# Two-stream transformer blocks with attention, gated feed-forward layers and product-key experts

A Trainium2 kernel in Tile, and a series of changes to it. Each change is traced through the code, then its result is given.

Chain `M` carries the token stream `x` through feed-forward, attention and expert layers, while chain `B` carries the context stream `cx`; each chain has its own tags, SBUF pools and PSUM slots. Most weights are loaded into `raw`, split by ScalarE and VectorE into a rounded part `H` and a remainder `L`, and multiplied on TensorE with three matmuls per product. Attention computes scores in PSUM, exponentials on ScalarE into `Pt`, transposes on TensorE through PSUM into `sb`, and output matmuls into `po`. The context expert layer gathers rows by indirect DMA from GPSIMD, and VectorE reduces and accumulates them. Dependencies between tiles are tracked by the framework, which adds the semaphore waits and gives each tile a slot of its tag at its first write.

## The inputs

The reference program's inputs, by name, type and shape:

~~~text
x: float32 [1, 256, 1024]
norm_g: float32 [2, 3, 1024]
ffn_w_gate: float32 [2, 2, 1024, 2752]
ffn_w_up: float32 [2, 2, 1024, 2752]
ffn_w_down: float32 [2, 2, 2752, 1024]
ev_w_in: float32 [1, 1024, 1792]
ev_w_out: float32 [1, 1024, 1024]
ev_conv_w: float32 [1, 31, 512]
ev_conv_b: float32 [1, 512]
ev_ln_g: float32 [1, 512]
ev_ln_b: float32 [1, 512]
ev_q_norm_g: float32 [1, 64]
ev_k_norm_g: float32 [1, 64]
ev_sinks: float32 [1, 8]
od_w_in: float32 [1, 1024, 2048]
od_w_out: float32 [1, 1024, 1024]
od_q_norm_g: float32 [1, 64]
od_k_norm_g: float32 [1, 64]
od_pool_w: float32 [1, 4, 128, 128]
od_pool_scale: float32 [1, 512]
c_2: float32 [1, 1024]
ctx_2: float32 [1, 256, 1024]
c_ctx_2: float32 [1024]
w_mod_2: float32 [2, 1024, 6144]
b_mod_2: float32 [2, 6144]
norm1_g_2: float32 [2, 1024]
norm2_g_2: float32 [2, 1024]
w_in_even_2: float32 [1, 1024, 3072]
w_out_even_2: float32 [1, 1024, 1024]
na_rpb_2: float32 [1, 8, 15, 31]
diff_lambda_2: float32 [1, 4, 64]
diff_subln_g_2: float32 [1, 128]
w_in_odd_2: float32 [1, 1024, 1536]
w_out_odd_2: float32 [1, 1024, 1024]
swa_sink_2: float32 [1, 16]
peer_wq_2: float32 [2, 1024, 2048]
peer_keys_2: float32 [2, 8, 2, 128, 128]
peer_u_2: float32 [2, 16384, 1024]
peer_v_2: float32 [2, 16384, 1024]
final_g_2: float32 [1024]
~~~

## The kernel

This version passes the check below. Parts that the changes do not touch are left out, as marked.

~~~python
import numpy as np
import concourse.bass as bass
import concourse.tile as tile
from concourse import mybir
F = mybir.dt.float32
R = mybir.dt.float32r
I32 = mybir.dt.int32
U32 = mybir.dt.uint32
AF = mybir.ActivationFunctionType
OP = mybir.AluOpType
AX = mybir.AxisListType
PSUM = bass.MemoryType.PSUM
D, S, P, KD = 1024, 256, 128, 8
FF = 2752
FT = (FF + P - 1) // P
EPS = 1e-6
NEG = -1e30
BIG = 3e38
LAM0 = 0.8 - 0.6
NE = 16384
RING0, RING1 = 32, 64
BG = 1000000
ROWS = 2
def _pm(v):
    v = np.asarray(v)
    return np.moveaxis(v.reshape(-1, P), -1, 0)
def _mt(w):
    k, n = w.shape
    return w.reshape(k // P, P, n // P, P).transpose(1, 2, 0, 3).reshape(P, -1)
def _rt(w):
    k, n = w.shape
    return w.reshape(k // P, P, n).transpose(1, 0, 2).reshape(P, -1)
def _pair_cols(w, nh):
    k = w.shape[0]
    return w.reshape(k, 2, nh // 2, 64).transpose(0, 2, 1, 3).reshape(k, nh * 64)
def _gqa_cols(w):
    k = w.shape[0]
    return w.reshape(k, 2, 2, 4, 64).transpose(0, 1, 3, 2, 4).reshape(k, 1024)
VEC = {}
def _vecs(i):
    cols, at = [], 0
    def put(name, a):
        nonlocal at
        a = np.ascontiguousarray(a).reshape(P, -1)
        VEC[name] = (at, a.shape[1])
        at += a.shape[1]
        cols.append(a)
# ... lines 48 to 62 left out
CON = {}
def _consts():
    cols, at = [], 0
    def put(name, a):
        nonlocal at
        a = np.asarray(a, np.float32).reshape(P, -1)
        CON[name] = (at, a.shape[1])
        at += a.shape[1]
        cols.append(a)
# ... lines 72 to 92 left out
    put("iota16", np.tile(np.arange(16), (P, 1)))
    put("iota", np.tile(p, (P, 1)))
    return np.concatenate(cols, axis=1)
MSK = ("ev", "odm", "odc", "win")
# ... lines 97 to 116 left out
def prep(i):
# ... lines 118 to 132 left out
    a["gu"] = np.concatenate([body, tail], axis=2).reshape(4 * P, -1)
    a["dn"] = i["ffn_w_down"].reshape(4 * FF, D)
    w = i["ev_w_in"][0]
    a["evw"] = _mt(np.concatenate([w[:, :1024], _pair_cols(w[:, 1024:1536], 8), w[:, 1536:]], axis=1))
    w = i["ev_w_out"][0]
    a["evo"] = _mt(np.concatenate([w[:512], w[512:].reshape(2, 4, 64, D).transpose(1, 0, 2, 3).reshape(512, D)]))
    w = i["od_w_in"][0]
    a["odw"] = np.concatenate([_mt(w[:, :1024]), _rt(w[:, 1024:1536]), _mt(w[:, 1536:])], axis=1)
    a["odo"] = _mt(i["od_w_out"][0])
    a["plw"] = i["od_pool_w"][0].transpose(1, 0, 2).reshape(P, -1)
    w = i["w_in_even_2"][0]
    a["e2w"] = np.concatenate([_mt(w[:, :1024]), _rt(w[:, 1024:1536]), _mt(w[:, 1536:2560]), _rt(w[:, 2560:])], axis=1)
    a["e2o"] = _mt(i["w_out_even_2"][0])
    w = i["w_in_odd_2"][0]
    a["o2w"] = np.concatenate([_mt(_gqa_cols(w[:, :1024])), _mt(w[:, 1024:1280]), _rt(w[:, 1280:])], axis=1)
    a["o2o"] = _mt(_gqa_cols(i["w_out_odd_2"][0].T).T)
    a["wmod"] = i["w_mod_2"].reshape(2 * D, 6 * D)
    a["wq"] = np.concatenate([_mt(x) for x in i["peer_wq_2"]])
    k = i["peer_keys_2"]
    a["keys"] = k.reshape(2, 16, P, P).transpose(0, 3, 1, 2).reshape(2 * P, -1)
    a["pu"] = i["peer_u_2"][0]
    a["ut"] = i["peer_u_2"].reshape(2, P, P, KD, P).transpose(0, 4, 2, 3, 1).reshape(2 * P, -1)
    a["pv"] = i["peer_v_2"].reshape(2 * NE, D)
    return {n: np.ascontiguousarray(x) for n, x in a.items()}
class Chain:
    def __init__(self, name, ppool, ps, dma):
        self.name, self.ppool, self.ps, self.dma = name, ppool, ps, dma
        self.cls = {}
    def use(self, pool, **bufs):
        for c, n in bufs.items():
            self.cls[c.strip("_")] = (pool, n)
        return self
class Kern:
    def __init__(self, tc, ap, out, dbg=None):
        self.tc, self.nc, self.ap, self.out, self.dbg = tc, tc.nc, ap, out, dbg or {}
        self.n = 0
    def nm(self, s):
        self.n += 1
        return f"{s}{self.n}"
    def tap(self, name, ap):
        if name in self.dbg:
            self.nc.sync.dma_start(self.dbg[name], ap)
    def const(self, shape, dt=F, name=None):
        return self.cpool.tile(shape, dt, name=name or self.nm("c"))
    def t(self, ch, cls, shape, dt=F):
        n = int(np.prod(shape[1:]))
        lim = {"8": 2048, "4": 1024, "2": 512, "1": 256, "u": 288, "s": 16, "r": 1024, "k": 1024, "x": 1024, "g": 128, "H": 1024, "L": 1024, "a": 256}[cls]
        assert n <= lim, (cls, shape)
        pool, bufs = ch.cls[cls]
        tl = pool.tile([P, lim], dt, name=self.nm(ch.name + cls), tag=ch.name + cls, bufs=bufs)
        v = tl[:, :n]
        if len(shape) == 3:
            v = v.rearrange("p (a b) -> p a b", a=shape[1])
        elif len(shape) == 4:
            v = v.rearrange("p (a b c) -> p a b c", a=shape[1], b=shape[2])
        return v
    def t8(self, ch, dt=F):
        if "8" in ch.cls:
            v = self.t(ch, "8", [P, KD, S], dt)
            return [v[:, k, :] for k in range(KD)]
        v = [self.t(ch, "4", [P, 4, S], dt) for _ in range(2)]
        return [v[k // 4][:, k % 4, :] for k in range(KD)]
    def p(self, ch, n=512):
        tl = ch.ppool.tile([P, 512], F, name=self.nm(ch.name + "p"), tag=ch.name + "p", bufs=ch.ps)
        return tl[:, :n]
    def vec(self, name, i=0, n=1):
        at, _ = VEC[name]
        return self.vt[:, at + i:at + i + n]
    def con(self, name):
        at, n = CON[name]
        return self.ct[:, at:at + n]
    def wt(self, ch, src, rows=P):
        nc = self.nc
        n = src.shape[-1]
        raw = self.t(ch, "r", [P, 1024])
        L = self.t(ch, "L", [P, 1024], R)
        H = self.t(ch, "H", [P, 1024], R)
        f = raw[:rows, :n]
        ch.dma.dma_start(f, src)
        nc.scalar.copy(H[:rows, :n], f)
        nc.vector.tensor_tensor(out=L[:rows, :n], in0=f, in1=H[:rows, :n].bitcast(F), op=OP.subtract)
        return H, L
    def mm3(self, out, w, x, first=True, last=True, skip=False):
        (wh, wl), (xh, xl) = w, x
        mm = self.nc.tensor.matmul
        mm(out, wh, xh, start=first, stop=False, skip_group_check=skip)
        mm(out, wh, xl, start=False, stop=False, skip_group_check=skip)
        mm(out, wl, xh, start=False, stop=last, skip_group_check=skip)
    def split(self, src, H, L, eng=None):
        self.nc.scalar.copy(H, src)
        self.nc.vector.tensor_tensor(out=L, in0=src, in1=H.bitcast(F), op=OP.subtract)
    def mtiles(self, ch, w, ms, x, evac, col0=0, kd=KD):
        xH, xL = x
        ms = list(ms)
        for i in range(0, len(ms), 2):
            grp = ms[i:i + 2]
            ps = self.p(ch)
            for j, m in enumerate(grp):
                c = col0 + m * kd * P
                H, L = self.wt(ch, w[:, c:c + kd * P])
                o = ps[:, j * S:(j + 1) * S]
                for k in range(kd):
                    sl = slice(k * P, (k + 1) * P)
                    self.mm3(o, (H[:, sl], L[:, sl]), (xH[k], xL[k]), k == 0, k == kd - 1)
            for j, m in enumerate(grp):
                evac(m, ps[:, j * S:(j + 1) * S])
    def rtiles(self, ch, w, col0, n, x, evac):
# ... lines 240 to 242 left out
        for i in range(KD // per):
            c = col0 + i * 1024
            H, L = self.wt(ch, w[:, c:c + 1024])
# ... lines 246 to 267 left out
    def sumsq(self, ch, srcs, w):
        ps = self.p(ch, S)
        for i, s in enumerate(srcs):
            q = self.t(ch, "1", [P, S])
            self.nc.scalar.activation(q, s, AF.Square)
            self.nc.tensor.matmul(ps, w, q, start=i == 0, stop=i == len(srcs) - 1)
        return ps
    def norm(self, ch, x, a, sh=None, keep=False):
        nc = self.nc
        r = self.rstd(ch, self.sumsq(ch, [x[:, k, :] for k in range(KD)], self.con("ones")), 1.0 / D)
        H, L = self.t8(ch, R), self.t8(ch, R)
        h = self.t8(ch) if keep else None
        for k in range(KD):
            t = h[k] if keep else self.t(ch, "1", [P, S])
            nc.vector.scalar_tensor_tensor(out=t, in0=x[:, k, :], scalar=a[:, k:k + 1], in1=r, op0=OP.mult, op1=OP.mult)
            if sh is not None:
                nc.scalar.activation(t, t, AF.Identity, bias=sh[:, k:k + 1])
            self.split(t, H[k], L[k])
        return (H, L, h) if keep else (H, L)
    def axpy(self, x, ps, s):
        self.nc.vector.scalar_tensor_tensor(out=x, in0=ps, scalar=s, in1=x, op0=OP.mult, op1=OP.add)
    def ffn(self, ch, x, fi, a):
        nc = self.nc
        hH, hL = self.norm(ch, x, a)
        acc = [self.p(ch) for _ in range(4)]
        gu, dn = self.ap["gu"], self.ap["dn"]
        pend = None
        def down(m, rows, gH, gL):
            H, L = self.wt(ch, dn[fi * FF + m * P:fi * FF + m * P + rows, :], rows)
            for j in range(KD):
                o = acc[j // 2][:, (j % 2) * S:(j % 2 + 1) * S]
                sl = slice(j * P, (j + 1) * P)
                self.mm3(o, (H[:rows, sl], L[:rows, sl]), (gH[:rows], gL[:rows]),
                         m == 0 and j % 2 == 0, m == FT - 1 and j % 2 == 1, skip=True)
        for m in range(FT):
            rows = min(P, FF - m * P)
            ps = self.p(ch)
            for g in range(2):
                c = m * 2 * KD * P + g * KD * rows
                H, L = self.wt(ch, gu[fi * P:(fi + 1) * P, c:c + KD * rows])
                for k in range(KD):
                    sl = slice(k * rows, (k + 1) * rows)
                    self.mm3(ps[:rows, g * S:(g + 1) * S], (H[:, sl], L[:, sl]), (hH[k], hL[k]),
                             k == 0, k == KD - 1)
            t = self.t(ch, "1", [P, S])
            nc.scalar.activation(t[:rows], ps[:rows, :S], AF.Silu)
            nc.vector.tensor_tensor(out=t[:rows], in0=ps[:rows, S:], in1=t[:rows], op=OP.mult)
            gH = self.t(ch, "1", [P, S], R)
            gL = self.t(ch, "1", [P, S], R)
            self.split(t[:rows], gH[:rows], gL[:rows])
            if pend:
                down(*pend)
            pend = (m, rows, gH, gL)
        down(*pend)
        for j in range(KD):
            self.axpy(x[:, j, :], acc[j // 2][:, (j % 2) * S:(j % 2 + 1) * S], 0.5)
    def probs(self, ch, q, segs, sink=None, mult=None, causal=False, norm=True):
        nc = self.nc
        ns = len(segs)
        cls = "2" if ns == 1 else "4"
        Pt = self.t(ch, cls, [P, 2, ns * S])
        nm = self.t(ch, "s", [P, 2])
        l = self.t(ch, "s", [P, 4])
        for qt in range(2):
            n = P if causal and qt == 0 else S
            ps = self.p(ch)
            for i, (k, m) in enumerate(segs):
                nc.tensor.matmul(ps[:, i * S:i * S + n], q[:, qt * P:(qt + 1) * P], k[:, :n], start=True, stop=True)
            init = sink if sink is not None else BIG
            b = nm[:, qt:qt + 1]
            sm = {}
            for i, (k, m) in enumerate(segs):
                o = ps[:, i * S:i * S + n]
                if m is None:
                    assert sink is None or i
                    if init is BIG:
                        nc.vector.tensor_reduce(out=b, in_=o, axis=AX.X, op=OP.max, negate=True)
                    else:
                        z = self.t(ch, "s", [P, 1])
                        nc.vector.tensor_reduce(out=z, in_=o, axis=AX.X, op=OP.max, negate=True)
                        nc.vector.tensor_tensor(out=b, in0=z, in1=init, op=OP.min)
                else:
                    sm[i] = self.t(ch, "1", [P, n])
                    nc.vector.tensor_tensor_reduce(out=sm[i], in0=o, in1=m[:, qt, :n], scale=-1.0, scalar=init,
                                                   op0=OP.add, op1=OP.min, accum_out=b)
                init = b
            for i, (k, m) in enumerate(segs):
                o = Pt[:, qt, i * S:i * S + n]
                src, sc = (sm[i], -1.0) if i in sm else (ps[:, i * S:i * S + n], 1.0)
                acc = l[:, 2 * i + qt:2 * i + qt + 1]
                if mult is None:
                    nc.scalar.activation(o, src, AF.Exp, bias=b, scale=sc, accum_out=acc)
                else:
                    nc.scalar.activation(o, src, AF.Exp, bias=b, scale=sc)
                    nc.vector.scalar_tensor_tensor(out=o, in0=o, scalar=1.0, in1=mult[:, qt, :n], op0=OP.mult,
                                                   op1=OP.mult, accum_out=acc)
        lt = l[:, 0:2]
        if ns == 2:
            nc.vector.tensor_tensor(out=lt, in0=lt, in1=l[:, 2:4], op=OP.add)
        if sink is not None:
            e = self.t(ch, "s", [P, 2])
            for qt in range(2):
                nc.scalar.activation(e[:, qt:qt + 1], sink, AF.Exp, bias=nm[:, qt:qt + 1], scale=-1.0)
            nc.vector.tensor_tensor(out=lt, in0=lt, in1=e, op=OP.add)
        r = self.t(ch, "s", [P, 2])
        nc.vector.reciprocal(r, lt)
        if not norm:
            return Pt, r
        for qt in range(2):
            n = P if causal and qt == 0 else ns * S
            nc.vector.tensor_scalar(Pt[:, qt, :n], Pt[:, qt, :n], r[:, qt:qt + 1], None, op0=OP.mult)
        return Pt
    def transP(self, ch, Pt, ns, causal=False):
        nc = self.nc
        out = []
        for i in range(ns):
            ps = self.p(ch)
            sb = self.t(ch, "2", [P, 2, S])
            for st in range(2):
                for qt in range(2):
                    if causal and st == 1 and qt == 0:
                        continue
                    c = i * S + st * P
                    nc.tensor.transpose(ps[:, st * S + qt * P:st * S + (qt + 1) * P], Pt[:, qt, c:c + P], self.con("ident"))
            if causal:
                nc.scalar.copy(sb[:, 0, :], ps[:, :S])
                nc.scalar.copy(sb[:, 1, P:], ps[:, S + P:])
            else:
                nc.scalar.copy(sb.rearrange("p a b -> p (a b)"), ps)
            for st in range(2):
                out.append((sb[:, st, :], 1 if causal and st == 1 else 0))
        return out
    def pv(self, out, pT, vs):
        n = len(pT)
        for i, ((pt, q0), v) in enumerate(zip(pT, vs)):
            self.nc.tensor.matmul(out[:, q0 * P:], v, pt[:, q0 * P:], start=i == 0, stop=i == n - 1)
    def heads(self, ch, specs, oH, oL, tile0):
        for j, pair in enumerate(specs):
            po = self.p(ch, S)
            for s, sp in enumerate(pair):
                Pt = self.probs(ch, sp["q"], sp["segs"], sp.get("sink"), sp.get("mult"), sp.get("causal", False))
                pT = self.transP(ch, Pt, len(sp["segs"]), sp.get("causal", False))
                self.pv(po[s * 64:(s + 1) * 64, :], pT, sp["vs"])
            self.split(po, oH[tile0 + j], oL[tile0 + j])
    def headnorm(self, ch, ps, g, scale=None):
        nc = self.nc
        r = self.rstd(ch, self.sumsq(ch, [ps], self.con("blk")), 1.0 / 64)
        return r
    def bcast_mask(self, ch, i, cls="2"):
        m = self.t(ch, cls, [P, 2, S])
        self.nc.sync.dma_start(m, self.ap["msk"][:, i * 512:(i + 1) * 512].rearrange("p (a b) -> p a b", a=2))
        return m
    def even1(self, ch, x, a):
        nc = self.nc
        W = self.ap["evw"]
        h = self.norm(ch, x, a)
        val, u = {}, {}
        def ev_val(m, ps):
            val[m] = self.t(ch, "1", [P, S])
            nc.scalar.copy(val[m], ps)
        def ev_gate(m, ps):
            g = self.t(ch, "1", [P, S])
            nc.scalar.activation(g, ps, AF.Sigmoid)
            u[m - 4] = self.t(ch, "u", [P, 30 + S])
            nc.gpsimd.memset(u[m - 4][:, :30], 0.0)
            nc.vector.tensor_tensor(out=u[m - 4][:, 30:], in0=val[m - 4], in1=g, op=OP.mult)
# ... lines 434 to 436 left out
        def hn(dst, key, g):
            def f(m, ps):
                r = self.headnorm(ch, ps, g)
                dst[m] = self.t(ch, "1", [P, S])
                nc.vector.scalar_tensor_tensor(out=dst[m], in0=ps, scalar=g, in1=r, op0=OP.mult, op1=OP.mult)
            return f
# ... lines 443 to 482 left out
    def odd1(self, ch, x, a):
        nc = self.nc
        W = self.ap["odw"]
        h = self.norm(ch, x, a)
        q, kk, u = {}, {}, {}
        def hn(dst, g):
            def f(m, ps):
                r = self.headnorm(ch, ps, g)
                dst[m] = self.t(ch, "1", [P, S])
                nc.vector.scalar_tensor_tensor(out=dst[m], in0=ps, scalar=g, in1=r, op0=OP.mult, op1=OP.mult)
            return f
# ... lines 494 to 499 left out
        def ev_u(m, ps):
            u[m] = self.t(ch, "1", [P, S])
            nc.scalar.copy(u[m], ps)
# ... lines 503 to 518 left out
        for g in range(4):
# ... lines 520 to 532 left out
            ps = self.p(ch, S)
            sl = slice(g * P, (g + 1) * P)
            self.mm3(ps, (plw[0][:, sl], plw[1][:, sl]), (pH, pL))
            t = self.t(ch, "1", [P, S])
            nc.vector.tensor_scalar(t, ps, self.vec("pool_scale", g), None, op0=OP.mult)
            self.split(t, oH[4 + g], oL[4 + g])
        self.mtiles(ch, self.ap["odo"], range(8), (oH, oL), lambda m, ps: self.axpy(x[:, m, :], ps, 1.0))
    def modsetup(self):
        self.sc = self.const([P, KD, 2])
        self.nc.scalar.activation(self.sc.rearrange("p a b -> p (a b)"), self.vec("c", 0, 16), AF.Silu)
        self.mod = [(self.const([P, 2, 6, KD]), self.const([P, 2, 2, KD])) for _ in range(2)]
    def modulation(self, ch, l):
        nc = self.nc
        mod, ga = self.mod[l]
        for r in range(3):
            ps = self.p(ch)
            for k in range(KD):
                for h in range(2):
                    raw = self.t(ch, "r", [P, 1024])
                    row = l * D + k * P
                    ch.dma.dma_start(raw, self.ap["wmod"][row:row + P, r * 2048 + h * 1024:r * 2048 + (h + 1) * 1024])
                    for j in range(2):
                        q = (2 * h + j) * 32
                        nc.tensor.matmul(ps[q:q + 2, :], self.sc[:, k, :], raw[:, j * 512:(j + 1) * 512], start=k == 0,
                                         stop=k == KD - 1, skip_group_check=True)
            sb = self.t(ch, "2", [P, 512])
            nc.gpsimd.memset(sb, 0.0)
            for j in range(4):
                nc.scalar.copy(sb[32 * j:32 * j + 2, :], ps[32 * j:32 * j + 2, :])
            pt = self.p(ch)
            for i in range(4):
                nc.tensor.transpose(pt[:, i * P:(i + 1) * P], sb[:, i * P:(i + 1) * P], self.con("ident"))
            for t in range(2):
                m = slice(r * 16, (r + 1) * 16)
                nc.vector.tensor_tensor(out=mod[:, t].rearrange("p a b -> p (a b)")[:, m].rearrange("p (j i) -> p j i", j=4),
                                        in0=pt.rearrange("p (i j q) -> p q j i", i=4, j=4)[:, t],
                                        in1=self.vec("b_mod", l * 48 + r * 16, 16).rearrange("p (j i) -> p j i", j=4), op=OP.add)
        for t in range(2):
            for i, (nm, c) in enumerate((("norm1", 1), ("norm2", 4))):
                nc.vector.scalar_tensor_tensor(out=ga[:, t, i], in0=mod[:, t, c], scalar=1.0,
                                               in1=self.vec(nm, l * KD, KD), op0=OP.add, op1=OP.mult)
    def rope(self, ch, ps, cos, sin):
        nc = self.nc
        t0 = self.t(ch, "1", [P, S])
        nc.scalar.copy(t0, ps)
        p2 = self.p(ch, S)
        nc.tensor.matmul(p2, self.con("perm"), t0, start=True, stop=True)
        b = self.t(ch, "1", [P, S])
        nc.vector.tensor_tensor(out=b, in0=p2, in1=self.con(sin), op=OP.mult)
        nc.vector.tensor_tensor(out=t0, in0=t0, in1=self.con(cos), op=OP.mult)
        o = self.t(ch, "1", [P, S])
        nc.vector.tensor_tensor(out=o, in0=t0, in1=b, op=OP.add)
        return o
    def e2_proj(self, ch, h, rope):
        nc = self.nc
        W = self.ap["e2w"]
        d = {}
        kv = None if rope else [self.t(ch, "k", [P, 4, S]) for _ in range(2)]
        def cp(key, scale, dst=None):
            def f(m, ps):
                o = self.t(ch, "1", [P, S]) if dst is None else dst[:, m % 4, :]
                nc.scalar.activation(o, ps, AF.Copy, scale=scale)
                d[key, m % 4] = o
            return f
        def rp(key, c, s):
            def f(m, ps):
                d[key, m % 4] = self.rope(ch, ps, c, s)
            return f
        va, vb = (self.t(ch, "4" if rope else "k", [P, 2, 512]) for _ in range(2))
        self.mtiles(ch, W, range(0, 4), h, cp("qa", 0.125))
        self.mtiles(ch, W, range(4, 8), h, cp("ka", 1.0, kv and kv[0]))
        self.rtiles(ch, W, 8192, 512, h, lambda tt, ps: nc.scalar.copy(va[:, tt, :], ps))
        self.mtiles(ch, W, range(0, 4), h, rp("qb", "cos8", "sin8") if rope else cp("qb", 0.125), col0=12288)
        self.mtiles(ch, W, range(4, 8), h, rp("kb", "cos", "sin") if rope else cp("kb", 1.0, kv[1]),
                    col0=12288)
        self.rtiles(ch, W, 20480, 512, h, lambda tt, ps: nc.scalar.copy(vb[:, tt, :], ps))
        d["va"], d["vb"] = va, vb
        return d
    def e2_attn(self, ch, d, c, x, gate):
        nc = self.nc
        oH, oL = self.t8(ch, R), self.t8(ch, R)
        specs = []
        for j in range(4):
            pair = []
            if c:
                nb = self.t(ch, "4", [P, 2, 2, S])
                nc.sync.dma_start(nb, self.ap["nab"][:, j * 1024:(j + 1) * 1024].rearrange("p (h a b) -> p h a b", h=2, a=2))
            for s in range(2):
                b = slice(s * 64, (s + 1) * 64)
                hh = 2 * j + s
                hs = slice(hh * 64, (hh + 1) * 64)
                segs = [(c["ka", j][b], None)] if c else []
                segs.append((d["ka", j][b], nb[:, s] if c else None))
                vs = ([c["va"][:, t, hs] for t in range(2)] if c else []) + [d["va"][:, t, hs] for t in range(2)]
                pair.append(dict(q=d["qa", j][b], segs=segs, vs=vs))
            self.heads(ch, [pair], oH, oL, j)
        for j in range(4):
            E, r = [], []
            for s in range(2):
                b = slice(s * 64, (s + 1) * 64)
                segs = ([(c["kb", j][b], None)] if c else []) + [(d["kb", j][b], None)]
                e, rr = self.probs2(ch, d["qb", j][b], segs)
                E.append(e)
                r.append(rr)
            ns = len(segs)
            r1 = self.t(ch, "s", [P, 2])
            nc.vector.tensor_scalar(r1, r[1], self.lam, None, op0=OP.mult)
            for qt in range(2):
                nc.vector.tensor_scalar(E[1][:, qt], E[1][:, qt], r1[:, qt:qt + 1], None, op0=OP.mult)
                nc.vector.scalar_tensor_tensor(out=E[0][:, qt], in0=E[0][:, qt], scalar=r[0][:, qt:qt + 1], in1=E[1][:, qt],
                                               op0=OP.mult, op1=OP.subtract)
            pT = self.transP(ch, E[0], ns)
            vsl = slice(j * P, (j + 1) * P)
            vs = ([c["vb"][:, t, vsl] for t in range(2)] if c else []) + [d["vb"][:, t, vsl] for t in range(2)]
            po = self.p(ch, S)
            self.pv(po, pT, vs)
            rr = self.rstd(ch, self.sumsq(ch, [po], self.con("ones")), 1.0 / P)
            t = self.t(ch, "1", [P, S])
            nc.vector.scalar_tensor_tensor(out=t, in0=po, scalar=self.subg, in1=rr, op0=OP.mult, op1=OP.mult)
            self.split(t, oH[4 + j], oL[4 + j])
        self.mtiles(ch, self.ap["e2o"], range(8), (oH, oL), lambda m, ps: self.axpy(x[:, m, :], ps, gate[:, m:m + 1]))
    def probs2(self, ch, q, segs):
        nc = self.nc
        ns = len(segs)
        E = self.t(ch, "2" if ns == 1 else "4", [P, 2, ns * S])
# ... lines 658 to 669 left out
    def o2(self, ch, x, hx, hc, gate):
        nc = self.nc
        W = self.ap["o2w"]
        q, kx, kc = {}, {}, {}
        self.mtiles(ch, W, range(8, 10), hc, lambda m, ps: (kc.__setitem__(m - 8, self.t(ch, "1", [P, S])),
                                                          nc.scalar.copy(kc[m - 8], ps)))
        vx = self.t(ch, "2", [P, 2, S])
        vc = self.t(ch, "2", [P, 2, S])
        self.rtiles(ch, W, 10240, S, hc, lambda tt, ps: nc.scalar.copy(vc[:, tt, :], ps))
        self.mtiles(ch, W, range(8, 10), hx, lambda m, ps: kx.__setitem__(m - 8, self.rope(ch, ps, "cos", "sin")))
        self.rtiles(ch, W, 10240, S, hx, lambda tt, ps: nc.scalar.copy(vx[:, tt, :], ps))
        self.mtiles(ch, W, range(0, 8), hx, lambda m, ps: q.__setitem__(m, self.rope(ch, ps, "cos8", "sin8")))
        oH, oL = self.t8(ch, R), self.t8(ch, R)
        mask = self.bcast_mask(ch, 3)
        for j in range(8):
            a = j // 4
            pair = []
            for s in range(2):
                kv = 2 * a + s
                hh = kv * 4 + j % 4
                b = slice(s * 64, (s + 1) * 64)
                ks = slice(kv * 64, (kv + 1) * 64)
                pair.append(dict(q=q[j][b], segs=[(kx[a][b], mask), (kc[a][b], None)], sink=self.nsink[:, 8 + hh:9 + hh],
                                 vs=[vx[:, t, ks] for t in range(2)] + [vc[:, t, ks] for t in range(2)]))
            self.heads(ch, [pair], oH, oL, j)
        self.mtiles(ch, self.ap["o2o"], range(8), (oH, oL), lambda m, ps: self.axpy(x[:, m, :], ps, gate[:, m:m + 1]))
    def route(self, ch, h, layer):
        nc = self.nc
        keys = self.ap["keys"][layer * P:(layer + 1) * P, :]
        W = self.ap["wq"][layer * P:(layer + 1) * P, :]
        sv = [self.t(ch, "1", [P, 16, 16]) for _ in range(2)]
        si = [self.t(ch, "1", [P, 16, 16], U32) for _ in range(2)]
        def top(vals, m8, i8, n=P):
            nc.vector.max(out=m8[:, 0:8], in_=vals)
            nc.vector.max_index(out=i8[:, 0:8], in_max=m8[:, 0:8], in_values=vals)
            nc.vector.match_replace(out=vals, in_to_replace=m8[:, 0:8], in_values=vals, imm_value=-BIG)
            nc.vector.max(out=m8[:, 8:16], in_=vals)
            nc.vector.max_index(out=i8[:, 8:16], in_max=m8[:, 8:16], in_values=vals)
        def ev(m, ps):
            qT = self.t(ch, "1", [P, S])
            nc.scalar.copy(qT, ps)
            ky = self.t(ch, "1", [P, P])
            ch.dma.dma_start(ky, keys[:, m * P:(m + 1) * P])
            pp = self.p(ch, S)
            for tt in range(2):
                nc.tensor.matmul(pp[:, tt * P:(tt + 1) * P], qT[:, tt * P:(tt + 1) * P], ky, start=True, stop=True)
            sc = self.t(ch, "1", [P, 2, P])
            nc.scalar.copy(sc.rearrange("p a b -> p (a b)"), pp)
            for tt in range(2):
                top(sc[:, tt], sv[tt][:, m], si[tt][:, m])
        self.mtiles(ch, W, range(16), h, ev)
        res = []
        io = self.con("iota16")[:, None, :].to_broadcast([P, 16, 16])
        for tt in range(2):
            sif = self.t(ch, "1", [P, 16, 16])
            nc.vector.tensor_copy(sif, si[tt])
            fv = self.t(ch, "1", [P, 8, 16])
            fi = self.t(ch, "1", [P, 8, 16], U32)
# ... lines 728 to 758 left out
    def peer_dense(self, ch, x, layer, a, sh, gate, ring):
# ... lines 760 to 764 left out
        for tt in range(2):
# ... lines 766 to 770 left out
            for c in range(8):
                st = self.t(ch, "8", [P, P, 16])
                for q in range(4):
                    t0 = c * 16 + q * 4
                    A = self.t(ch, "2", [P, 4, P])
                    nc.vector.tensor_tensor(out=A, in0=tr[:, 0, t0:t0 + 4, None].to_broadcast([P, 4, P]),
                                            in1=iota[:, None, :].to_broadcast([P, 4, P]), op=OP.is_equal)
                    B = self.t(ch, "2", [P, 4, P])
# ... lines 779 to 790 left out
        G = None
        acc = None
        for e in range(P + ring):
            if e < P:
                H, L = self.wt(ch, ut[:, e * 1024:(e + 1) * 1024])
# ... lines 796 to 806 left out
            if v % 8 == 0:
                G = self.t(ch, "8", [P, 16, 8, 16])
# ... lines 809 to 816 left out
            H, L = self.wt(ch, pv[:, v, :])
            for j in range(KD):
                sl = slice(j * P, (j + 1) * P)
                self.mm3(acc[j // 2][:, (j % 2) * S:(j % 2 + 1) * S], (H[:, sl], L[:, sl]), (wH, wL),
                         v == 0 and j % 2 == 0, v == P - 1 and j % 2 == 1, skip=True)
        for j in range(KD):
            self.axpy(x[:, j, :], acc[j // 2][:, (j % 2) * S:(j % 2 + 1) * S], gate[:, j:j + 1])
    def gather_route(self, ch, x, layer, a, sh):
        nc = self.nc
        H, L, h32 = self.norm(ch, x, a, sh, keep=True)
        res = self.route(ch, (H, L), layer)
        out = []
        for tt in range(2):
            hr = self.t(ch, "4", [P, 1024])
            for half in range(2):
                ps = self.p(ch)
                for k in range(4):
                    nc.tensor.transpose(ps[:, k * P:(k + 1) * P], h32[half * 4 + k][:, tt * P:(tt + 1) * P], self.con("ident"))
                nc.scalar.copy(hr[:, half * 512:(half + 1) * 512], ps)
            i1, i2, g = res[tt]
            ef = self.t(ch, "1", [P, P])
            nc.vector.scalar_tensor_tensor(out=ef, in0=i1.rearrange("p a b -> p (a b)"), scalar=128.0,
                                           in1=i2.rearrange("p a b -> p (a b)"), op0=OP.mult, op1=OP.add)
            idx = self.t(ch, "g", [P, P], I32)
            nc.vector.tensor_copy(idx, ef)
            gg = self.t(ch, "g", [P, P])
            nc.vector.tensor_copy(gg, g.rearrange("p a b -> p (a b)"))
            out.append((hr, idx, gg))
        return out
    def gather(self, ch, x, routes, gate):
        nc = self.nc
        pu, pv = self.ap["pu"], self.ap["pv"]
        for tt, (hr, idx, g) in enumerate(routes):
            act = self.t(ch, "g", [P, P])
            for k in range(P):
                r = self.t(ch, "x", [P, 1024])
                nc.gpsimd.indirect_dma_start(out=r, out_offset=None, in_=pu,
                                             in_offset=bass.IndirectOffsetOnAxis(ap=idx[:, k:k + 1], axis=0))
                nc.vector.tensor_tensor_reduce(out=r, in0=r, in1=hr, scale=1.0, scalar=0.0, op0=OP.mult, op1=OP.add,
                                               accum_out=act[:, k:k + 1])
            w = self.t(ch, "g", [P, P])
            nc.scalar.activation(w, act, AF.Gelu)
            nc.vector.tensor_tensor(out=w, in0=w, in1=g, op=OP.mult)
            acc = self.t(ch, "4", [P, 1024])
            for k in range(P):
                r = self.t(ch, "x", [P, 1024])
                nc.gpsimd.indirect_dma_start(out=r, out_offset=None, in_=pv,
                                             in_offset=bass.IndirectOffsetOnAxis(ap=idx[:, k:k + 1], axis=0))
                if k == 0:
                    nc.vector.tensor_scalar(acc, r, w[:, 0:1], None, op0=OP.mult)
                else:
                    nc.vector.scalar_tensor_tensor(out=acc, in0=r, scalar=w[:, k:k + 1], in1=acc, op0=OP.mult, op1=OP.add)
            for half in range(2):
                ps = self.p(ch)
                for k in range(4):
                    kk = half * 4 + k
                    nc.tensor.transpose(ps[:, k * P:(k + 1) * P], acc[:, kk * P:(kk + 1) * P], self.con("ident"))
                for k in range(4):
                    kk = half * 4 + k
                    self.axpy(x[:, kk, tt * P:(tt + 1) * P], ps[:, k * P:(k + 1) * P], gate[:, kk:kk + 1])
    def build(self):
        tc, nc, ap = self.tc, self.nc, self.ap
        from contextlib import ExitStack, contextmanager
        st = self.stages
        @contextmanager
        def late(off):
            p0 = tc.cur_priority
            tc.cur_priority = p0 + off
            yield
            tc.cur_priority = p0
        with ExitStack() as es:
            ec = es.enter_context
            sb = lambda n, e=ec: e(tc.tile_pool(name=n, bufs=1))
            self.cpool = sb("const")
            pp = ec(tc.tile_pool(name="ps", bufs=1, space=PSUM))
            dr = ec(tc.tile_pool(name="dram", bufs=1, space=bass.MemoryType.DRAM))
            self.gd = dr.tile([P, 16, 2048], F, name="gd")
            M = Chain("m", pp, 6, nc.sync).use(sb("w"), r=3, H=2, L=2)
            B = Chain("b", pp, 2, nc.gpsimd)
            self.eps = self.const([P, 1], name="eps")
            nc.vector.memset(self.eps, EPS)
            nv, ncn = ap["vec"].shape[1], ap["con"].shape[1]
            self.vt = self.const([P, nv], name="vec")
            self.ct = self.const([P, ncn], name="con")
            nc.sync.dma_start(self.vt, ap["vec"])
            nc.sync.dma_start(self.ct, ap["con"])
            x = self.const([P, KD, S], name="x")
            cx = self.const([P, KD, S], name="cx")
            nc.sync.dma_start(x, ap["xT"].rearrange("p (a b) -> p a b", a=KD))
            nc.scalar.dma_start(cx, ap["cT"].rearrange("p (a b) -> p a b", a=KD))
            row = self.const([P, 280], name="row")
            nc.scalar.dma_start(row, bass.AP(tensor=ap["row"].tensor, offset=ap["row"].offset, ap=[[0, P], [1, 280]]))
            self.nsink = self.const([P, 24], name="nsink")
            nc.vector.tensor_scalar(self.nsink, row[:, :24], -1.0, None, op0=OP.mult)
            e = self.const([P, 2], name="lame")
            scr = self.const([P, 64], name="lams")
            for i in range(2):
                nc.vector.tensor_tensor_reduce(out=scr, in0=row[:, 24 + 128 * i:88 + 128 * i],
                                               in1=row[:, 88 + 128 * i:152 + 128 * i], scale=1.0, scalar=0.0,
                                               op0=OP.mult, op1=OP.add, accum_out=e[:, i:i + 1])
            nc.scalar.activation(e, e, AF.Exp)
            self.lam = self.const([P, 1], name="lam")
            nc.vector.tensor_scalar(self.lam, e[:, 0:1], e[:, 1:2], LAM0, op0=OP.subtract, op1=OP.add)
            self.subg = self.const([P, 1], name="subg")
            nc.vector.tensor_scalar(self.subg, self.vec("subln"), 1.0 - LAM0, None, op0=OP.mult)
            self.modsetup()
            ng = lambda l, i: self.vec("norm_g", (l * 3 + i) * KD, KD)
            md = lambda l, t, c: self.mod[l][0][:, t, c]
            ga = lambda l, t, i: self.mod[l][1][:, t, i]
            gat = ExitStack()
            B.use(sb("gat", gat.enter_context), _4=6, x=ROWS, g=6, s=12)
            bkv = ExitStack()
            B.use(sb("bkv", bkv.enter_context), k=4)
            with ExitStack() as ph:
                e2 = ph.enter_context
                B.use(sb("bA", e2), _2=4, _1=14, r=2, H=1, L=1)
                M.use(sb("mA", e2), _8=2, _4=2, _2=6, _1=22, u=4, s=12)
                with late(0):
                    if "mod" in st:
                        self.modulation(B, 0)
                        self.modulation(B, 1)
                    if "ctx0" in st:
                        hc = self.norm(B, cx, ga(0, 1, 0), md(0, 1, 0))
                        dc = self.e2_proj(B, hc, False)
                        self.e2_attn(B, dc, None, cx, md(0, 1, 2))
                        self.tap("c_attn", cx)
                    if "ctx0p" in st:
                        routes = self.gather_route(B, cx, 0, ga(0, 1, 1), md(0, 1, 3))
                with late(BG):
                    if "ctx0p" in st:
                        self.gather(B, cx, routes, md(0, 1, 5))
                        self.tap("c_peer", cx)
                if "ffn0" in st:
                    self.ffn(M, x, 0, ng(0, 0))
                    self.tap("x_ffn0", x)
                if "even1" in st:
                    self.even1(M, x, ng(0, 1))
                    self.tap("x_even1", x)
                if "ffn1" in st:
                    self.ffn(M, x, 1, ng(0, 2))
                    self.ffn(M, x, 2, ng(1, 0))
                    self.tap("x_ffn2", x)
                if "odd1" in st:
                    self.odd1(M, x, ng(1, 1))
                    self.tap("x_odd1", x)
                if "ffn3" in st:
                    self.ffn(M, x, 3, ng(1, 2))
                    self.tap("x_ffn3", x)
            with ExitStack() as ph:
                M.use(sb("mA2", ph.enter_context), _8=3, _4=6, _2=6, _1=30, s=12)
                if "x0" in st:
                    hx = self.norm(M, x, ga(0, 0, 0), md(0, 0, 0))
                    dx = self.e2_proj(M, hx, True)
                    self.e2_attn(M, dx, dc, x, md(0, 0, 2))
                    self.tap("x_attn0", x)
            bkv.close()
            with ExitStack() as ph:
                M.use(sb("mB", ph.enter_context), _8=6, _2=6, _1=22, s=12, a=RING0 + 1)
                if "x0p" in st:
                    self.peer_dense(M, x, 0, ga(0, 0, 1), md(0, 0, 3), md(0, 0, 5), RING0)
                    self.tap("x_peer0", x)
            gat.close()
            with ExitStack() as ph:
                M.use(sb("mC", ph.enter_context), _8=4, _4=6, _2=8, _1=28, s=12)
                if "x1" in st:
                    hc = self.norm(M, cx, ga(1, 1, 0), md(1, 1, 0))
                    hx = self.norm(M, x, ga(1, 0, 0), md(1, 0, 0))
                    self.o2(M, x, hx, hc, md(1, 0, 2))
                    self.tap("x_attn1", x)
            with ExitStack() as ph:
                M.use(sb("mD", ph.enter_context), _8=6, _2=6, _1=24, s=12, a=RING1 + 1)
                if "x1p" in st:
                    self.peer_dense(M, x, 1, ga(1, 0, 1), md(1, 0, 3), md(1, 0, 5), RING1)
                    self.tap("x_peer1", x)
# ... lines 991 to 996 left out
ALL = ("ffn0", "even1", "ffn1", "odd1", "ffn3", "mod", "ctx0", "x0", "ctx0p", "x0p", "x1", "x1p")
def kernel(**inputs):
# ... lines 999 to 1002 left out
    ap = {n: nc.dram_tensor("in_" + n, a.shape, mybir.dt.from_np(a.dtype), kind="ExternalInput").ap() for n, a in arrays.items()}
    out = nc.dram_tensor("out", (P, KD * S), F, kind="ExternalOutput").ap()
# ... lines 1005 to 1012 left out
~~~

## The check

Each version is built for the chip and then run in the instruction-level simulator with its race detector on. The run must end, and the outputs must be finite and agree with the reference within bounds. A version can fail by a data race (a PSUM bank conflict among them), a semaphore race, a deadlock, NaN or inf, wrong values, a read of memory that it has not written, or a refusal by the build. The simulator fills memory that was never written with NaN and refuses most reads of bytes that still belong to an earlier tile. Tile gives a tile its slot at its first write; tiles of one tag take their slots in the order in which the code first writes them, while other ready work may be reordered; a deadlock over slots is found when the kernel is built.

## Change 1, to the kernel above

~~~diff
--- before.py
+++ after.py
@@ -19,8 +19,7 @@
 LAM0 = 0.8 - 0.6
 NE = 16384
 RING0, RING1 = 32, 64
-BG = 1000000
-ROWS = 2
+BG = 0
 def _pm(v):
     v = np.asarray(v)
     return np.moveaxis(v.reshape(-1, P), -1, 0)
@@ -176,7 +175,7 @@
         return self.cpool.tile(shape, dt, name=name or self.nm("c"))
     def t(self, ch, cls, shape, dt=F):
         n = int(np.prod(shape[1:]))
-        lim = {"8": 2048, "4": 1024, "2": 512, "1": 256, "u": 288, "s": 16, "r": 1024, "k": 1024, "x": 1024, "g": 128, "H": 1024, "L": 1024, "a": 256}[cls]
+        lim = {"8": 2048, "4": 1024, "2": 512, "1": 256, "u": 288, "s": 16, "r": 1024, "k": 1024, "g": 128, "H": 1024, "L": 1024, "a": 256}[cls]
         assert n <= lim, (cls, shape)
         pool, bufs = ch.cls[cls]
         tl = pool.tile([P, lim], dt, name=self.nm(ch.name + cls), tag=ch.name + cls, bufs=bufs)
@@ -821,11 +820,11 @@
                          v == 0 and j % 2 == 0, v == P - 1 and j % 2 == 1, skip=True)
         for j in range(KD):
             self.axpy(x[:, j, :], acc[j // 2][:, (j % 2) * S:(j % 2 + 1) * S], gate[:, j:j + 1])
-    def gather_route(self, ch, x, layer, a, sh):
+    def peer_gather(self, ch, x, layer, a, sh, gate):
         nc = self.nc
         H, L, h32 = self.norm(ch, x, a, sh, keep=True)
         res = self.route(ch, (H, L), layer)
-        out = []
+        pu, pv = self.ap["pu"], self.ap["pv"]
         for tt in range(2):
             hr = self.t(ch, "4", [P, 1024])
             for half in range(2):
@@ -834,32 +833,25 @@
                     nc.tensor.transpose(ps[:, k * P:(k + 1) * P], h32[half * 4 + k][:, tt * P:(tt + 1) * P], self.con("ident"))
                 nc.scalar.copy(hr[:, half * 512:(half + 1) * 512], ps)
             i1, i2, g = res[tt]
-            ef = self.t(ch, "1", [P, P])
+            ef = self.t(ch, "g", [P, P])
             nc.vector.scalar_tensor_tensor(out=ef, in0=i1.rearrange("p a b -> p (a b)"), scalar=128.0,
                                            in1=i2.rearrange("p a b -> p (a b)"), op0=OP.mult, op1=OP.add)
             idx = self.t(ch, "g", [P, P], I32)
+            assert layer == 0
             nc.vector.tensor_copy(idx, ef)
-            gg = self.t(ch, "g", [P, P])
-            nc.vector.tensor_copy(gg, g.rearrange("p a b -> p (a b)"))
-            out.append((hr, idx, gg))
-        return out
-    def gather(self, ch, x, routes, gate):
-        nc = self.nc
-        pu, pv = self.ap["pu"], self.ap["pv"]
-        for tt, (hr, idx, g) in enumerate(routes):
             act = self.t(ch, "g", [P, P])
             for k in range(P):
-                r = self.t(ch, "x", [P, 1024])
+                r = self.t(ch, "4", [P, 1024])
                 nc.gpsimd.indirect_dma_start(out=r, out_offset=None, in_=pu,
                                              in_offset=bass.IndirectOffsetOnAxis(ap=idx[:, k:k + 1], axis=0))
                 nc.vector.tensor_tensor_reduce(out=r, in0=r, in1=hr, scale=1.0, scalar=0.0, op0=OP.mult, op1=OP.add,
                                                accum_out=act[:, k:k + 1])
             w = self.t(ch, "g", [P, P])
             nc.scalar.activation(w, act, AF.Gelu)
-            nc.vector.tensor_tensor(out=w, in0=w, in1=g, op=OP.mult)
+            nc.vector.tensor_tensor(out=w, in0=w, in1=g.rearrange("p a b -> p (a b)"), op=OP.mult)
             acc = self.t(ch, "4", [P, 1024])
             for k in range(P):
-                r = self.t(ch, "x", [P, 1024])
+                r = self.t(ch, "4", [P, 1024])
                 nc.gpsimd.indirect_dma_start(out=r, out_offset=None, in_=pv,
                                              in_offset=bass.IndirectOffsetOnAxis(ap=idx[:, k:k + 1], axis=0))
                 if k == 0:
@@ -924,14 +916,14 @@
             md = lambda l, t, c: self.mod[l][0][:, t, c]
             ga = lambda l, t, i: self.mod[l][1][:, t, i]
             gat = ExitStack()
-            B.use(sb("gat", gat.enter_context), _4=6, x=ROWS, g=6, s=12)
+            B.use(sb("gat", gat.enter_context), _4=7, g=8, s=12)
             bkv = ExitStack()
             B.use(sb("bkv", bkv.enter_context), k=4)
             with ExitStack() as ph:
                 e2 = ph.enter_context
                 B.use(sb("bA", e2), _2=4, _1=14, r=2, H=1, L=1)
                 M.use(sb("mA", e2), _8=2, _4=2, _2=6, _1=22, u=4, s=12)
-                with late(0):
+                with late(BG):
                     if "mod" in st:
                         self.modulation(B, 0)
                         self.modulation(B, 1)
@@ -941,10 +933,7 @@
                         self.e2_attn(B, dc, None, cx, md(0, 1, 2))
                         self.tap("c_attn", cx)
                     if "ctx0p" in st:
-                        routes = self.gather_route(B, cx, 0, ga(0, 1, 1), md(0, 1, 3))
-                with late(BG):
-                    if "ctx0p" in st:
-                        self.gather(B, cx, routes, md(0, 1, 5))
+                        self.peer_gather(B, cx, 0, ga(0, 1, 1), md(0, 1, 3), md(0, 1, 5))
                         self.tap("c_peer", cx)
                 if "ffn0" in st:
                     self.ffn(M, x, 0, ng(0, 0))
@@ -971,7 +960,7 @@
                     self.tap("x_attn0", x)
             bkv.close()
             with ExitStack() as ph:
-                M.use(sb("mB", ph.enter_context), _8=6, _2=6, _1=22, s=12, a=RING0 + 1)
+                M.use(sb("mB", ph.enter_context), _8=6, _2=6, _1=24, s=12, a=RING0 + 1)
                 if "x0p" in st:
                     self.peer_dense(M, x, 0, ga(0, 0, 1), md(0, 0, 3), md(0, 0, 5), RING0)
                     self.tap("x_peer0", x)
~~~

The change fuses `gather_route` and `gather` into `peer_gather`, traces it at priority offset 0, and puts the gathered rows in class `"4"` with resized pools. Two things are to be checked: whether seven `"4"` slots cover `h32`, `hr`, `acc` and the rotating `r` in first-write order, and whether `g`, now read in place from `route`'s result, keeps its class `"1"` slot until `w` is formed.

Chain `B` has no class `"8"`, so `t8` takes two class `"4"` tiles. `norm` with `keep=True` first-writes six: two each for `h32`, `H` and `L`; `hr` of `tt` 0 takes the seventh slot. `H` and `L` are last read by the projections in `route`, which `idx` needs anyway, so four slots return for the rows. Each `r` is released by the one VectorE instruction that reads it. Even if `h32` held two, the new `hr` one and the earlier `acc` one, three would be left for `r`.

`ef`, `idx`, `act` and `w` make four class `"g"` tiles per `tt`, eight in all for eight slots. The slot of `g` is released only after the multiply into `w` reads it. Beyond `route`'s results for its own `tt`, that multiply depends on `act`, `r`, `hr`, `idx` and `ef`, all in classes `"4"` and `"g"`, so a class `"1"` tile written after those results and waiting for that slot is never upstream of its release.

Per partition `gat` shrinks from 35 to 32 KiB besides `s`, while `mB` grows by 2 KiB, so the space still suffices.

Verdict: it passes the check.

Result: the version passed the check.

## Change 2, to the kernel above

This one passes the check and is taken as given; a later change starts from it.

~~~diff
--- before.py
+++ after.py
@@ -193,7 +193,7 @@
         v = [self.t(ch, "4", [P, 4, S], dt) for _ in range(2)]
         return [v[k // 4][:, k % 4, :] for k in range(KD)]
     def p(self, ch, n=512):
-        tl = ch.ppool.tile([P, 512], F, name=self.nm(ch.name + "p"), tag=ch.name + "p", bufs=ch.ps)
+        tl = ch.ppool.tile([P, 512], F, name=self.nm(ch.name + "p"), tag="p", bufs=8)
         return tl[:, :n]
     def vec(self, name, i=0, n=1):
         at, _ = VEC[name]
@@ -402,12 +402,25 @@
         for i, ((pt, q0), v) in enumerate(zip(pT, vs)):
             self.nc.tensor.matmul(out[:, q0 * P:], v, pt[:, q0 * P:], start=i == 0, stop=i == n - 1)
     def heads(self, ch, specs, oH, oL, tile0):
-        for j, pair in enumerate(specs):
+        specs = list(specs)
+        def soft(j):
+            if callable(specs[j]):
+                specs[j] = specs[j]()
+            return [self.probs(ch, sp["q"], sp["segs"], sp.get("sink"), sp.get("mult"), sp.get("causal", False))
+                    for sp in specs[j]]
+        nxt = soft(0)
+        for j in range(len(specs)):
+            Ps, pair = nxt, specs[j]
+            if j + 1 < len(specs):
+                nxt = soft(j + 1)
             po = self.p(ch, S)
-            for s, sp in enumerate(pair):
-                Pt = self.probs(ch, sp["q"], sp["segs"], sp.get("sink"), sp.get("mult"), sp.get("causal", False))
-                pT = self.transP(ch, Pt, len(sp["segs"]), sp.get("causal", False))
-                self.pv(po[s * 64:(s + 1) * 64, :], pT, sp["vs"])
+            pTs = [self.transP(ch, Pt, len(sp["segs"]), sp.get("causal", False)) for Pt, sp in zip(Ps, pair)]
+            n = len(pTs[0])
+            for i in range(n):
+                for s, sp in enumerate(pair):
+                    pt, q0 = pTs[s][i]
+                    self.nc.tensor.matmul(po[s * 64:(s + 1) * 64, q0 * P:], sp["vs"][i], pt[:, q0 * P:], start=i == 0,
+                                          stop=i == n - 1, skip_group_check=True)
             self.split(po, oH[tile0 + j], oL[tile0 + j])
     def headnorm(self, ch, ps, g, scale=None):
         nc = self.nc
@@ -612,7 +625,7 @@
         nc = self.nc
         oH, oL = self.t8(ch, R), self.t8(ch, R)
         specs = []
-        for j in range(4):
+        def spec(j):
             pair = []
             if c:
                 nb = self.t(ch, "4", [P, 2, 2, S])
@@ -625,7 +638,8 @@
                 segs.append((d["ka", j][b], nb[:, s] if c else None))
                 vs = ([c["va"][:, t, hs] for t in range(2)] if c else []) + [d["va"][:, t, hs] for t in range(2)]
                 pair.append(dict(q=d["qa", j][b], segs=segs, vs=vs))
-            self.heads(ch, [pair], oH, oL, j)
+            return pair
+        self.heads(ch, [lambda j=j: spec(j) for j in range(4)], oH, oL, 0)
         for j in range(4):
             E, r = [], []
             for s in range(2):
@@ -681,6 +695,7 @@
         self.mtiles(ch, W, range(0, 8), hx, lambda m, ps: q.__setitem__(m, self.rope(ch, ps, "cos8", "sin8")))
         oH, oL = self.t8(ch, R), self.t8(ch, R)
         mask = self.bcast_mask(ch, 3)
+        specs = []
         for j in range(8):
             a = j // 4
             pair = []
@@ -691,7 +706,8 @@
                 ks = slice(kv * 64, (kv + 1) * 64)
                 pair.append(dict(q=q[j][b], segs=[(kx[a][b], mask), (kc[a][b], None)], sink=self.nsink[:, 8 + hh:9 + hh],
                                  vs=[vx[:, t, ks] for t in range(2)] + [vc[:, t, ks] for t in range(2)]))
-            self.heads(ch, [pair], oH, oL, j)
+            specs.append(pair)
+        self.heads(ch, specs, oH, oL, 0)
         self.mtiles(ch, self.ap["o2o"], range(8), (oH, oL), lambda m, ps: self.axpy(x[:, m, :], ps, gate[:, m:m + 1]))
     def route(self, ch, h, layer):
         nc = self.nc
~~~

## Change 3, on top of change 2

~~~diff
--- before.py
+++ after.py
@@ -695,7 +695,6 @@
         self.mtiles(ch, W, range(0, 8), hx, lambda m, ps: q.__setitem__(m, self.rope(ch, ps, "cos8", "sin8")))
         oH, oL = self.t8(ch, R), self.t8(ch, R)
         mask = self.bcast_mask(ch, 3)
-        specs = []
         for j in range(8):
             a = j // 4
             pair = []
@@ -706,8 +705,7 @@
                 ks = slice(kv * 64, (kv + 1) * 64)
                 pair.append(dict(q=q[j][b], segs=[(kx[a][b], mask), (kc[a][b], None)], sink=self.nsink[:, 8 + hh:9 + hh],
                                  vs=[vx[:, t, ks] for t in range(2)] + [vc[:, t, ks] for t in range(2)]))
-            specs.append(pair)
-        self.heads(ch, specs, oH, oL, 0)
+            self.heads(ch, [pair], oH, oL, j)
         self.mtiles(ch, self.ap["o2o"], range(8), (oH, oL), lambda m, ps: self.axpy(x[:, m, :], ps, gate[:, m:m + 1]))
     def route(self, ch, h, layer):
         nc = self.nc
~~~

The change makes `o2` call `heads` once per pair inside its loop instead of once with all eight pairs, so pairs are no longer pipelined there. Two things are to be checked: whether a one-element `specs` list passes through `soft` and the loop with `oH[tile0 + j]` naming the right tile, and whether the `mC` slots of classes `"4"` and `"2"` cover the new first-write order.

`heads` receives `[pair]`, whose only entry is a list of two dictionaries, so `callable(specs[j])` is false and `soft(0)` returns two `Pt`. The loop runs once with index 0, and `j + 1 < len(specs)` is `1 < 1`, so no further `soft` is called. `split` names `oH[tile0 + 0]`, and `tile0` is the `j` of `o2`, 0 to 7. That covers the eight views which `t8` returns, each once.

Each pair has two segments, so a call first-writes two class `"4"` tiles, and `transP` releases them. The next call's two follow in order; even four live at once fit the six slots of `mC`. In class `"2"`, `vc`, `vx` and `mask` hold three slots. A pair's four `sb` can be live together because the interleaved matmuls alternate heads, making seven of eight. The following pair's first `sb` can take the eighth, and the others wait for `po` matmuls whose inputs already have slots. In tag `"p"`, `po` is first written before the next call's score tiles, so nothing later blocks that release.

Verdict: it passes the check.

Result: the version passed the check.

## Change 4, on top of change 1

~~~diff
--- before.py
+++ after.py
@@ -207,7 +207,7 @@
         L = self.t(ch, "L", [P, 1024], R)
         H = self.t(ch, "H", [P, 1024], R)
         f = raw[:rows, :n]
-        ch.dma.dma_start(f, src)
+        nc.sync.dma_start(f, src)
         nc.scalar.copy(H[:rows, :n], f)
         nc.vector.tensor_tensor(out=L[:rows, :n], in0=f, in1=H[:rows, :n].bitcast(F), op=OP.subtract)
         return H, L
~~~

The change issues every weight load in `wt` from `nc.sync`, so chain `B`'s loads leave the `nc.gpsimd` queue and share one with chain `M`'s. Two things are to be checked: whether loads of both chains waiting for `raw` slots on one in-order queue always make progress, and whether every `src` reaching `wt` is a plain copy of matching dtype that this queue accepts.

In `wt` the load is the first write of `raw`, so it gets its slot only after the readers of that slot's earlier tile have been placed. Those readers are the copy into `H` and the subtract into `L`, or the matmuls of `modulation`, of the same chain. Chain `B` has `r=2`, `H=1`, `L=1`, and chain `M` has `r=3`, `H=2`, `L=2`. `H` and `L` are released by the chain's own matmuls, whose loads stand earlier on the queue. A wait at the head of `nc.sync` therefore points only at work placed before it. Chain `M` takes `dc` from chain `B`, while chain `B` computes from `cx` and takes nothing of `x`, so sharing the queue closes no circle.

The slices for chain `B` come from `e2w`, `e2o` and `wq`, with 128 rows of at most 1024 contiguous values. Rounding to `R` is done afterwards by `nc.scalar.copy`, so the DMA neither casts, transposes nor accumulates. Chain `M` already loads `e2w` and `e2o` from `nc.sync`. Eight rows fall to each of 16 engines, far below the limit of 65,535 descriptors.

Verdict: it passes the check.

Result: the version passed the check.

## Change 5, on top of change 1

~~~diff
--- before.py
+++ after.py
@@ -543,6 +543,7 @@
     def modulation(self, ch, l):
         nc = self.nc
         mod, ga = self.mod[l]
+        pt = self.p(ch, 96)
         for r in range(3):
             ps = self.p(ch)
             for k in range(KD):
@@ -555,18 +556,17 @@
                         nc.tensor.matmul(ps[q:q + 2, :], self.sc[:, k, :], raw[:, j * 512:(j + 1) * 512], start=k == 0,
                                          stop=k == KD - 1, skip_group_check=True)
             sb = self.t(ch, "2", [P, 512])
-            nc.gpsimd.memset(sb, 0.0)
             for j in range(4):
                 nc.scalar.copy(sb[32 * j:32 * j + 2, :], ps[32 * j:32 * j + 2, :])
-            pt = self.p(ch)
-            for i in range(4):
-                nc.tensor.transpose(pt[:, i * P:(i + 1) * P], sb[:, i * P:(i + 1) * P], self.con("ident"))
-            for t in range(2):
-                m = slice(r * 16, (r + 1) * 16)
-                nc.vector.tensor_tensor(out=mod[:, t].rearrange("p a b -> p (a b)")[:, m].rearrange("p (j i) -> p j i", j=4),
-                                        in0=pt.rearrange("p (i j q) -> p q j i", i=4, j=4)[:, t],
-                                        in1=self.vec("b_mod", l * 48 + r * 16, 16).rearrange("p (j i) -> p j i", j=4), op=OP.add)
+            for j in range(4):
+                for i in range(4):
+                    m = r * 16 + j * 4 + i
+                    q = slice(32 * j, 32 * j + 2)
+                    nc.tensor.transpose(pt[:, 2 * m:2 * m + 2], sb[q, i * P:(i + 1) * P], self.con("ident")[q, q])
         for t in range(2):
+            nc.vector.tensor_tensor(out=mod[:, t].rearrange("p a b -> p (a b)"),
+                                    in0=pt.rearrange("p (m t) -> p t m", t=2)[:, t, :],
+                                    in1=self.vec("b_mod", l * 48, 48), op=OP.add)
             for i, (nm, c) in enumerate((("norm1", 1), ("norm2", 4))):
                 nc.vector.scalar_tensor_tensor(out=ga[:, t, i], in0=mod[:, t, c], scalar=1.0,
                                                in1=self.vec(nm, l * KD, KD), op0=OP.add, op1=OP.mult)
~~~

The change collects all of `modulation`'s transposes in one tile `pt`, transposes two-row slices of `sb` without clearing it first, and adds `b_mod` once after the rounds. Two things are to be checked: whether `sb[q, ...]` and `ident[q, q]` are legal matching transpose operands at every start partition including 96, and whether chain `B`'s two PSUM slots suffice with `pt` live across all three rounds.

`sb[q, ...]` and `ident[q, q]` both start at partition `32 * j` and have two rows; 0, 32, 64 and 96 are the array's row positions. The 2 by 2 block on the diagonal is an identity, and those `sb` rows were copied from `ps`, so the operands match and are written. In each round `ps` uses one `bp` slot and is released by four copies; `pt` holds the other across the rounds. Two slots suffice.

What decides is the row position. Two-row operands occupy one 32-row strip, so `j` 0 runs in the row tile at 0 and `j` 1 in the one at 32. Every transpose writes all 128 partitions of `pt`, one bank. In the first round, `j` 0 with `i` 3 writes columns 6 and 7; the next, `j` 1 with `i` 0, writes columns 8 and 9. It waits for the copy into `sb[32:34]`, but not for the earlier transpose.

The Trainium skill's PSUM page forbids different row tiles writing one bank and quadrant together; disjoint columns do not help. With two columns the chip gives silently wrong sums. The writes to `pt` race.

Verdict: it fails with a data race.

Result: the version failed with a data race.

~~~text
PsumBankConflict: PSUM bank conflict (core 0): PE WRITE(bp6_108) and the earlier PE WRITE(bp6_108) both use PSUM bank 1, partitions 0-31, and nothing orders them: the earlier instruction is PE instruction #189 and engine PE is only synchronized with PE instructions through #179. PSUM collision: two Tensor Engine matmuls from different row tiles (stationary operands at SBUF partitions 0 and 32, tiling mode 32x128) write the same PSUM bank quadrant (partitions 0-127 and 0-127) without ordering. The PE array runs different row tiles of one tiling mode concurrently; on trn2 this is NRT error 1004 (PSUM_COLLISION) at 4 or more fp32 columns per matmul and silently wrong sums at 1-2 columns. Order the two with a semaphore wait, or put them on different banks. (neuron-cc's scheduler fences such pairs, in a pass concourse does not run; Tile serializes the accesses to each PSUM bank.)
[cut]
~~~
